# A change to a kernel

A Trainium2 kernel in raw Bass. Each change is traced through the code before it is run; then its result is given, and at the end why.

## The inputs

From the reference program:

~~~python
D_MODEL = 1024
BATCH = 1
SEQ = 128
DEPTH = 1
DEC_BATCH = 1
DEC_SEQ = 2048
PAST_LEN = 256
GRID_W = 64
MIX_WIDTH = D_MODEL
POOL_WINDOWS = (2, 4, 8, 16)
POOL_WIDTH = MIX_WIDTH // 4
POOL_GROUP = POOL_WIDTH // len(POOL_WINDOWS)
ATTN_WIDTH = MIX_WIDTH - POOL_WIDTH
N_HEADS = 6
HEAD_DIM = ATTN_WIDTH // (2 * N_HEADS)
V_DIM = 2 * HEAD_DIM
IN_WIDTH = POOL_WIDTH + 3 * ATTN_WIDTH
N_EXPERTS = 16
CAPACITY_FACTOR = 2
D_EXPERT = D_MODEL
ROPE_BASE = 10000.0
EPS = 1e-6
Q_BLOCK = 128
kernel_name = "hybrid_pool_diffattn_ec_moe_diffusion_step"
_drawn_inputs = setup_inputs
def setup_inputs(seed: int = 0) -> dict:
    key = jax.random.key(seed)
    ks = jax.random.split(key, 32)
    f32 = jnp.float32
    nrm = lambda k, shape, s: jax.random.normal(k, shape, f32) * s
    D = D_MODEL
    return {
        "x_prompt": nrm(ks[0], (BATCH, SEQ, D), 1.0),
        "x_sample": nrm(ks[1], (DEC_BATCH, DEC_SEQ, D), 1.0),
        "cache_k": nrm(ks[2], (DEC_BATCH, DEPTH, PAST_LEN, N_HEADS, 2, HEAD_DIM), 1.0),
        "cache_v": nrm(ks[3], (DEC_BATCH, DEPTH, PAST_LEN, N_HEADS, V_DIM), 1.0),
        "c": nrm(ks[4], (DEC_BATCH, D), 1.0),
        "c_ctx": nrm(ks[5], (D,), 1.0),
        "norm1_g": 1.0 + nrm(ks[6], (DEPTH, D), 0.02),
        "norm2_g": 1.0 + nrm(ks[7], (DEPTH, D), 0.02),
        "w_ada": nrm(ks[8], (DEPTH, D, 6 * D), 0.5 * D ** -0.5),
        "b_ada": nrm(ks[9], (DEPTH, 6 * D), 0.02),
        "w_in": nrm(ks[10], (DEPTH, D, IN_WIDTH), D ** -0.5),
        "q_norm_g": 1.0 + nrm(ks[11], (DEPTH, HEAD_DIM), 0.02),
        "k_norm_g": 1.0 + nrm(ks[12], (DEPTH, HEAD_DIM), 0.02),
        "lambda_q1": nrm(ks[13], (DEPTH, HEAD_DIM), 0.1),
        "lambda_k1": nrm(ks[14], (DEPTH, HEAD_DIM), 0.1),
        "lambda_q2": nrm(ks[15], (DEPTH, HEAD_DIM), 0.1),
        "lambda_k2": nrm(ks[16], (DEPTH, HEAD_DIM), 0.1),
        "subln_g": 1.0 + nrm(ks[17], (DEPTH, V_DIM), 0.02),
        "w_pool": nrm(ks[18], (DEPTH, len(POOL_WINDOWS), POOL_GROUP, POOL_GROUP), POOL_GROUP ** -0.5),
        "pool_scale": 1.0 + nrm(ks[19], (DEPTH, POOL_WIDTH), 0.1),
        "w_out": nrm(ks[20], (DEPTH, MIX_WIDTH, D), MIX_WIDTH ** -0.5),
        "w_router": nrm(ks[21], (DEPTH, D, N_EXPERTS), D ** -0.5),
        "w_gate": nrm(ks[22], (DEPTH, N_EXPERTS, D, D_EXPERT), D ** -0.5),
        "w_up": nrm(ks[23], (DEPTH, N_EXPERTS, D, D_EXPERT), D ** -0.5),
        "w_down": nrm(ks[24], (DEPTH, N_EXPERTS, D_EXPERT, D), D_EXPERT ** -0.5),
    }
def setup_inputs(seed=0):
    import zlib
    import numpy as np
    out = dict(_drawn_inputs(seed))
    spreads = {}
    factors = {'cache_k': 6.348,
     'cache_v': 5.296,
     'norm1_g': 2.875,
     'norm2_g': 8.0,
     'q_norm_g': 8.0,
     'k_norm_g': 3.16,
     'lambda_q1': 8.0,
     'lambda_k1': 8.0,
     'lambda_q2': 8.0,
     'lambda_k2': 8.0,
     'subln_g': 8.0,
     'pool_scale': 4.328}
    for name, (base, spread) in spreads.items():
        noise = np.random.default_rng([zlib.crc32(name.encode()), seed]).standard_normal(out[name].shape)
        drawn = base * np.exp(spread * noise) if base else spread * noise
        out[name] = __import__('jax').numpy.asarray(drawn.astype(out[name].dtype))
    for name, factor in factors.items():
        out[name] = (out[name] * factor).astype(out[name].dtype)
    return out
~~~

## The kernel

This version passes the check below. Parts that the changes do not touch are left out, as marked.

~~~python
from contextlib import ExitStack
import numpy as np
import concourse.bass as bass
from concourse import mybir
F32 = mybir.dt.float32
F32R = mybir.dt.float32r
BF16 = mybir.dt.bfloat16
U32 = mybir.dt.uint32
ALU = mybir.AluOpType
ACT = mybir.ActivationFunctionType
AX = mybir.AxisListType.X
P = 128
D = 1024
KD = D // P
T = 2048
TP = 128
NS = T // P
NT = NS + 1
PAST = 256
NPAST = PAST // P
H = 6
HD = 64
POOL = 256
WINDOWS = (2, 4, 8, 16)
KEYS = PAST + T
# ... lines 26 to 32 left out
PAD = 8
# ... lines 34 to 40 left out
def clear_spent(pool, sems):
    for s in sems:
        pool.sem_clear(s)
class Bag:
    pass
class Slot:
    def __init__(self, h, i, j=None, odd=0, first=None):
        self.h, self.j, self.odd, self.first = h, j, odd, first
        self.i = i if j is None else first + 2 * j + odd
        ref = i if j is None else first + odd
        self.par = parity(h, ref)
        self.prev_par = 1 - self.par if ref or h >= 2 else 0
        self.zero = j is None and i == 0
        self.front, self.back, self.qkv, self.kq = kinds(h, ref)
# ... lines 55 to 73 left out
class Event:
    def __init__(self, sem, per, par=None, sync=None):
        self.sem, self.par, self.sync = sem, par, sync
        self.per, self.start, total = {}, {}, 0
        for step in all_steps():
# ... lines 79 to 90 left out
    def wait(self, eng, s, k=0):
        value = self.before(s) + k
        if isinstance(value, int):
            if value > 0:
                eng.wait_ge(self.sem, value)
        else:
            assert self.start[(s.h, s.first + s.odd)] + k > 0
            eng.wait_ge(self.sem, value)
# ... lines 99 to 106 stand in the diff
    with eng.Fori(0, (NS - 1 - first) // 2) as j:
# ... lines 108 to 111 left out
def stage_heads(nc, g, io, outs, held):
    GROUPS = ((0, 1024), (1024, KEYS))
    LAST_GROUPS = ((0, 1024), (1024, 2048), (2048, KEYS))
    BLOCKS = KEYS // P
    TGROUPS = [[0, 1]] + [list(range(b, b + 4)) for b in range(2, BLOCKS, 4)]
    W3 = 3 * P
    JOBS, LATE, SPAN = NS + 2, NS - 2, 2 * P + 2 * PAD
    sems = []
# ... lines 120 to 127 stand in the diff
            return sems[-1]
# ... lines 129 to 148 stand in the diff
        rot = sb("rot", [P, 4, HD])
        parts = sb("parts", [P, 4, 2, HD])
# ... lines 151 to 155 left out
        qTp_lent = lent("qTp_lent", 8 * P)
        qTp = sb("qTp", [P, 2, 4 * P], F32R)
# ... lines 158 to 163 stand in the diff
        cat = sb("cat_h", [P, 2, 2, P], F32R)
# ... lines 165 to 191 left out
        inv_w = sb("inv_w", [P, 2])
# ... lines 193 to 199 stand in the diff
        slabs = [x.rearrange("p (k n) -> p k n", k=KD) for x in (e_lent[:, 0:4096], e_lent[:, 4096:8192], kT_lent[:, 0:4096], hT_lent)]
        LP = T + 2 * PAD
# ... lines 202 to 204 left out
        xt = kT_lent[:, 4608:8704].rearrange("p (r d) -> p r d", r=4)
# ... lines 206 to 212 stand in the diff
        g1row = qT_lent
        gains = qTp_lent[:, 0:4 * HD].rearrange("p (u v c) -> p u v c", u=2, v=2)
        w_blk = ep
        p_tok = kTp_lent.rearrange("p (a n) -> p a n", a=2)
        picker = vp
# ... lines 218 to 223 stand in the diff
        slab2 = w_lent[:, 0:4096].rearrange("p (r k n) -> p r k n", r=2, k=KD)
        mod2 = w_lent[:, 4096:4096 + 1024]
        bias2 = w_lent[:, 5120:5120 + 1024]
# ... lines 227 to 233 stand in the diff
            return {"sample": 2 * len(LAST_GROUPS if h == H else GROUPS), "prompt": 2, None: 0}[front]
# ... lines 235 to 240 left out
        s_ready = event("s_ready", on_groups)
# ... lines 242 to 244 left out
        exp_done = event("exp_done", on_groups)
# ... lines 246 to 248 left out
        aT_ready, pv_part = event("aT_ready", on_back(5, 1)), event("pv_part", on_back(5, 1))
        aT_act = event("aT_act", lambda h, i, front, back, qkv, kq: {"sample": 5 if h == H else 4, "prompt": 1, None: 0}[back])
        aT_dve = event("aT_dve", lambda h, i, front, back, qkv, kq: 1 if back == "sample" and h < H else 0)
        o_done, o_sq_done, oms_done, orr_done, on_done, oT_ready, o_hi, o_lo = (
            event(n, on_back(1, 1)) for n in ("o_done", "o_sq_done", "oms_done", "orr_done", "on_done", "oT_ready", "o_hi", "o_lo"))
        cat_saved = [event(f"cat_saved{q}", on_back(16, 16), q) for q in range(2)]
        qkv_ready, qk_copied, v_copied = (event(n, on_qkv(1)) for n in ("qkv_ready", "qk_copied", "v_copied"))
# ... lines 256 to 262 left out
        slab_in = [sem(f"slab_in{q}") for q in range(4)]
# ... lines 264 to 270 stand in the diff
        hT_saved = [sem(f"hT_saved{q}") for q in range(2)]
# ... lines 272 to 278 left out
        pool_saved = [sem(f"pool_saved{q}") for q in range(2)]
        LATE_SAVED = 16 * (LATE // 2 + NS - LATE)
        ms_done, r4_done = event("ms4_done", on_kq(1)), event("r4_done", on_kq(1))
        sq_done = event("sq_done", on_kq(4))
        qkn_done, cos_done, rot_done, lo_done = (event(n, on_kq(1)) for n in ("qkn_done", "cos_done", "rot_done", "qk_lo"))
# ... lines 284 to 288 left out
        w_in, w_hi, w_lo = sem("w_in_h"), sem("w_hi"), sem("w_lo")
# ... lines 290 to 292 left out
        spent, g.spent = g.spent, sems
# ... lines 294 to 298 left out
        def pieces(s):
# ... lines 300 to 305 stand in the diff
            return ps_s[:, KEYS + P:KEYS + P + 64] if late(s) else ps_m[:, 0:64]
# ... lines 307 to 325 left out
        def _(sp):
# ... lines 327 to 417 left out
            with nc.allow_non_contiguous_dma(reason="1024 small constants"):
                sp.dma_start(c_raw[:, 0, :], io["c"].rearrange("b (k p) -> p (b k)", p=P)).then_inc(c_in, 16)
                sp.dma_start(c_raw[:, 1, :], io["c_ctx"].rearrange("(k p) -> p k", p=P)).then_inc(c_in, 16)
            for n in range(4):
                load_slab(n)
            sp.wait_ge(blk_zero, 2)
# ... lines 424 to 430 stand in the diff
            for n, name in enumerate(("lambda_q1", "lambda_k1", "lambda_q2", "lambda_k2")):
                sp.dma_start(parts[:, n, 0, :], io[name][0].partition_broadcast(P)).then_inc(lam_loaded, 16)
# ... lines 433 to 477 left out
            def load_first_halves(s):
# ... lines 479 to 481 left out
                bias = io["b_ada"][0, 2 * D:MODS].rearrange("(i j c) -> j i c", j=4, c=64)
                for j in range(4):
# ... lines 484 to 489 stand in the diff
                if s.h == 1 and s.zero:
# ... lines 491 to 524 left out
                if t.qkv and not t.zero:
                    cos_done.wait(sp, s, 1 if s.kq else 0)
                    sin_done.wait(sp, s, 2 if s.kq else 0)
# ... lines 528 to 533 stand in the diff
                run_steps(sp, h, body)
            sp.wait_ge(mod2_done.sem, NS + 1)
            rows = g.mod[:, 2 * D:MODS].rearrange("b (i j c) -> j b i c", j=4, c=64)
# ... lines 537 to 548 left out
        def dve_copies(s):
            return 1 if s.back == "sample" and s.h < H else 0
# ... lines 551 to 555 left out
        def _(pe):
# ... lines 557 to 625 left out
            def weighted(s, n):
                head = s.h - 1 if s.back == "sample" else s.h - 2
                blocks = TGROUPS[n] if s.back == "sample" else [0]
                if n == 4 and dve_copies(s):
                    aT_dve.wait(pe, s, 1)
                else:
                    aT_act.wait(pe, s, n + 1)
                if n == 0:
                    qk_copied.wait(pe, s)
# ... lines 635 to 654 stand in the diff
# ... lines 655 to 735 left out
            def project_pool(t):
                pe.wait_ge(x_hi, 2 * (t + 1))
                pe.wait_ge(x_lo, 2 * (t + 1))
# ... lines 739 to 746 stand in the diff
# ... lines 747 to 805 left out
            def late_body(s):
# ... lines 807 to 824 left out
                if late(p):
# ... lines 826 to 840 stand in the diff
# ... lines 841 to 890 left out
        def _(act):
# ... lines 892 to 899 left out
            def exps(s, c, some=slice(None)):
# ... lines 901 to 903 left out
                for n, (lo, hi) in list(enumerate(groups_of(s)))[some]:
# ... lines 905 to 912 left out
                    nc.scalar.activation(out, src, ACT.Exp, bias=negm[:, s.par, c:c + 1], scale=HD ** -0.5,
                                         accum_out=acc).then_inc(exp_done.sem, 1)
# ... lines 915 to 922 stand in the diff
                nc.scalar.activation(ms4[:], sq4[:], ACT.Copy, bias=EPS, scale=1.0 / HD).then_inc(ms_done.sem, 1)
# ... lines 924 to 1043 left out
            def late_body(s):
# ... lines 1045 to 1052 left out
                exps(s, 1, slice(0, 2))
# ... lines 1054 to 1059 stand in the diff
                square_out(s)
# ... lines 1061 to 1101 left out
            nc.scalar.activation(scT32[:, :, 0:2], cT[:], ACT.Silu).then_inc(c_silu, 1)
# ... lines 1103 to 1110 stand in the diff
            high_rows(0)
# ... lines 1112 to 1121 left out
        def _(pool):
# ... lines 1123 to 1164 left out
            def body(s):
                if s.h == H - 1 and s.j is None and s.i == 2:
                    qkv_ready.wait(pool, s)
                    nc.gpsimd.memset(w_lent[:, 4096:6144], 0.0).then_inc(blk_zero, 1)
                if s.h == H - 1 and s.j is None and s.i == NS - 1:
                    pool.wait_ge(past_ready, H)
                    nc.gpsimd.memset(scT_wide, 0.0).then_inc(blk_zero, 1)
                if s.kq:
                    rsqrt_kq(s)
                    rotate(s)
                if s.back:
# ... lines 1176 to 1181 stand in the diff
            nc.gpsimd.memset(g.ident[:], 0.0).then_inc(g.consts, 1)
# ... lines 1183 to 1200 left out
        def _(dve):
# ... lines 1202 to 1245 left out
            def negate(s, c):
# ... lines 1247 to 1254 left out
                else:
                    ins = nc.vector.tensor_scalar(out, mx[:, c, 2:3], mxc[:, c:c + 1], -HD ** -0.5, ALU.max, ALU.mult)
# ... lines 1257 to 1264 stand in the diff
                sin_done.wait(dve, s)
# ... lines 1266 to 1552 left out
            for n in range(4):
                mod_rows(n)
                if n >= 2:
# ... lines 1556 to 1558 left out
                    nc.vector.tensor_tensor(g1row[:, half], mod[:, 512 * n:512 * n + 512], g1row[:, half],
# ... lines 1560 to 1567 stand in the diff
# ... lines 1568 to 1589 left out
def stage_output(nc, g, io, outs, held):
    LOOP_FROM, LOOP_PAIRS = 3, 6
    sems = []
    with ExitStack() as ctx:
        def sb(name, shape, dt=F32):
            return ctx.enter_context(nc.sbuf_tensor(name, shape, dt))
# ... lines 1596 to 1609 stand in the diff
# ... lines 1610 to 1617 left out
# ... lines 1618 to 1624 stand in the diff
# ... lines 1625 to 1628 left out
# ... lines 1629 to 1634 stand in the diff
# ... lines 1635 to 1640 left out
        spent, g.spent = g.spent, sems
        block = ctx.enter_context(nc.Block())
        @block.sync
        def _(sp):
            def hold(sem_, value):
                wait_positive(sp, sem_, value)
                if not isinstance(value, int):
                    sp.sem_inc(passed, 1)
            def tile_of(t):
# ... lines 1650 to 1656 stand in the diff
                src = io["x_prompt"][0] if prompt else io["x_sample"][0].rearrange("(t p) d -> t p d", p=P)[
# ... lines 1658 to 1667 left out
            def body(t, par, prompt, before):
                if not isinstance(t, int):
                    load_cat(t + 1, 1 - par)
                    load_x(t + 1, 1 - par, 0)
                elif 0 < t < NT - 1:
                    load_cat(t + 1, 1 - par)
                    load_x(t + 1, 1 - par, int(t + 1 == NS))
                if isinstance(t, int) and t == 1:
                    for n in range(3):
                        load_row(1, n, gate_in)
                store(t, par, prompt, before)
# ... lines 1679 to 1691 stand in the diff
# ... lines 1692 to 1698 left out
        def _(pe):
            def turn(t, par):
                wait_positive(pe, h2_done, t + 1)
                wait_positive(pe, h2T_done, 2 * t)
                for half in range(2):
                    for k in range(4 * half, 4 * half + 4):
                        mm = nc.tensor.transpose(ps_t[:, half, (k % 4) * P:(k % 4) * P + P], h2[:, par, k * P:k * P + P],
                                                 g.ident[:])
                    mm.then_inc(h2T_ready, 1)
# ... lines 1708 to 1717 left out
# ... lines 1718 to 1731 stand in the diff
                mm.then_inc(y_ready, 1)
                if not (isinstance(t, int) and t == 0):
                    logits(t - 1, 1 - par)
            run_tiles(pe, body)
            turn(NT - 1, 0)
# ... lines 1737 to 1746 stand in the diff
# ... lines 1747 to 1759 left out
            def body(t, par, prompt, before):
# ... lines 1761 to 1765 left out
# ... lines 1766 to 1772 stand in the diff
                nc.vector.tensor_tensor(x1[:, par, :], x1[:, par, :], xt[:, par, :], ALU.add).then_inc(x1_done, 1)
# ... lines 1774 to 1786 left out
                nc.vector.tensor_tensor(h2[:, par, :], h2[:, par, :], rows[:, prompt, 1, :], ALU.add).then_inc(h2_done, 1)
            run_tiles(dve, body)
# ... lines 1789 to 1797 stand in the diff
# ... lines 1798 to 1804 left out
            def body(t, par, prompt, before):
                if not (isinstance(t, int) and t == 0):
                    copies(t - 1)
                    exponentials(t - 1)
                wait_positive(act, x1_done, t + 1)
                wait_positive(act, ss_done, t)
                wait_positive(act, ms_done, t)
                nc.scalar.activation(junk[:], x1[:, par, :], ACT.Square, accum_out=ss[:, par:par + 1]).then_inc(ss_done, 1)
# ... lines 1813 to 1816 left out
        def _(pool):
            def body(t, par, prompt, before):
                wait_positive(pool, ms_done, t + 1)
                wait_positive(pool, scaled, t - 1)
                nc.gpsimd.tensor_tensor(rinv[:, par:par + 1], ms[:, par:par + 1], g.nhalf[:, 0:1],
# ... lines 1822 to 1828 stand in the diff
    g.h2p = ctx.enter_context(nc.sbuf_tensor("h2_prompt", [P, D], F32))
    g.gate2 = ctx.enter_context(nc.sbuf_tensor("gate2", [P, 2, D], F32))
    g.raw_in = [ctx.enter_context(nc.semaphore(f"raw_in{q}")) for q in range(RAW)]
    g.w_hi, g.w_lo, g.h2p_in, g.gate2_in = (
        ctx.enter_context(nc.semaphore(n)) for n in ("e_whi", "e_wlo", "h2p_in", "gate2_in"))
# ... lines 1834 to 1837 left out
def stage_select(nc, g, io, held):
    ROUNDS, STEPS, SIGNED, LIFT = 10, 8, 1024, 2.0 ** 100
    sems = []
    with ExitStack() as ctx:
        def sb(name, shape, dt=F32):
            return ctx.enter_context(nc.sbuf_tensor(name, shape, dt))
        def sem(name):
            sems.append(held.enter_context(nc.semaphore(name)))
            return sems[-1]
# ... lines 1847 to 1878 left out
        spread, turned, turned_s, turned_p, made_lanes = (sem(n) for n in ("spread", "sel_turned", "sel_act", "sel_dve", "made_lanes"))
        tried, judged, found_digit, th_ready, counted = (sem(n) for n in ("tried", "judged", "found_digit", "th_ready", "counted"))
        odd_made, bound_made, lift_done, tallied, halved = (
            sem(n) for n in ("odd_made", "bound_made", "lift_done", "tallied", "halved"))
        step, ranks, iotas, low_part = sem("sel_step"), sem("ranks"), sem("iotas"), sem("low_part")
        RATIO = CAP // CAPP
        spent, g.spent = g.spent, sems
# ... lines 1886 to 1897 left out
        def _(dve):
# ... lines 1899 to 1921 left out
            for n in range(2):
                dve.wait_ge(turned_s, n + 1)
                nc.vector.tensor_scalar(odd[:, 512 * n:512 * n + 512].bitcast(U32), affT[:, 512 * n:512 * n + 512].bitcast(U32),
                                        1, None, ALU.bitwise_or).then_inc(odd_made, 1)
            dve.wait_ge(turned, 4)
# ... lines 1927 to 1933 stand in the diff
# ... lines 1934 to 1953 left out
                if shared:
                    nc.vector.scalar_tensor_tensor(bound[:], digit[:], offset[:, 1:2], cand[:], ALU.bitwise_or,
                                                   ALU.bitwise_or).then_inc(bound_made, 1)
# ... lines 1957 to 1965 stand in the diff
            wide_done = made[0]
# ... lines 1967 to 2001 left out
        def _(pool):
# ... lines 2003 to 2007 left out
# ... lines 2008 to 2024 stand in the diff
# ... lines 2025 to 2027 left out
# ... lines 2028 to 2033 stand in the diff
                act.wait_ge(turned, n + 1)
                src = ps_w[:, n, :] if n < 4 else ps_rp[:, 0:P]
                nc.scalar.copy(affT[:, 512 * n:min(512 * n + 512, NT * P)], src).then_inc(turned_s, 1)
            for r in range(ROUNDS - 1):
# ... lines 2038 to 2045 left out
                if s < EARLY:
# ... lines 2047 to 2049 left out
                    sl = slice(1024 * second, 1024 * second + 1024)
# ... lines 2051 to 2058 left out
            def turn(n):
                pe.wait_ge(spread, n // 2 + 1 if n < 4 else 2)
                for t in range(4 * n, min(4 * n + 4, NT)):
                    at = (t % 4) * P
                    mm = nc.tensor.transpose(ps_w[:, n, at:at + P] if n < 4 else ps_rp[:, 0:P],
                                             wide[:, t].rearrange("p k e -> p (k e)"), g.ident[:])
                mm.then_inc(turned, 1)
# ... lines 2066 to 2088 left out
def stage_experts(nc, g, io, outs):
# ... lines 2090 to 2092 left out
    with ExitStack() as ctx:
        def sb(name, shape, dt=F32):
            return ctx.enter_context(nc.sbuf_tensor(name, shape, dt))
        def sem(name):
            sems.append(ctx.enter_context(nc.semaphore(name)))
            return sems[-1]
        raw, w, h2p, gate2 = g.raw, g.ew, g.h2p, g.gate2
# ... lines 2100 to 2121 left out
        raw_in, w_hi, w_lo, h2p_in, gate2_in = g.raw_in, g.w_hi, g.w_lo, g.h2p_in, g.gate2_in
# ... lines 2123 to 2151 left out
            def body(e, before, more):
                for s in range(0 if before else RAW, SLABS):
                    if not before and s == RAW:
                        sp.wait_ge(gathered, 32)
                    n = SLABS * e + s
                    wait_positive(sp, w_lo, n - RAW + 1)
                    if not isinstance(e, int):
                        sp.sem_inc(passed, 1)
                    sp.dma_start(raw[:, s % RAW, :].rearrange("p (k n) -> p k n", n=256), slab_source(io, e, s)
                                 ).then_inc(raw_in[s % RAW], 16)
# ... lines 2162 to 2189 left out
            def body(e, before, more):
                if more:
                    gather(e + 1)
                scatter(e, more)
# ... lines 2194 to 2218 left out
            def turn(e, p):
                if p == 0:
                    wait_positive(pe, gathered, 32 * e + 32)
                    wait_positive(pe, found_done, 2 * e + 2)
                bank = turned_at(e, p)
                wait_positive(pe, xT_lo, 0 if isinstance(e, int) and e == 0 else PAIRS * e + p)
                for m in range(2):
                    at = (2 * p + m) * P
                    for n in range(2):
                        mm = nc.tensor.transpose(bank[:, m, n * P:n * P + P], xg[:, n, at:at + P], g.ident[:])
                mm.then_inc(xT_ready, 1)
# ... lines 2230 to 2464 left out
def build(nc, io, outs, stop=None):
    g = Bag()
    g.mod = nc.dram_tensor("mod_d", (2, MODS), F32).ap()
    g.hT = nc.dram_tensor("hT_d", (NT, P, 2 * KD * P), F32).ap()
    g.cat = nc.dram_tensor("cat_d", (NT, P, KD, 2, P), F32).ap()
# ... lines 2470 to 2472 left out
        def sb(name, shape, dt=F32):
            return ctx.enter_context(nc.sbuf_tensor(name, shape, dt))
# ... lines 2475 to 2477 left out
        g.spent = []
# ... lines 2479 to 2485 left out
        g.vals = sb("vals", [P, NT, NE, 5], BF16)
# ... lines 2487 to 2496 left out
    half = HD // 2
# ... lines 2498 to 2509 left out
    for w, width in enumerate(WINDOWS):
        rows = slice(64 * (w % 2), 64 * (w % 2) + 64)
# ... lines 2512 to 2529 left out
    io = {name: nc.dram_tensor(name, a.shape, F32, kind="ExternalInput").ap() for name, a in arrays.items()}
# ... lines 2531 to 2534 left out
~~~

## The check

Each version is built for the chip and then run in the instruction-level simulator with its race detector on. The run must end, and the outputs must be finite and agree with the reference within bounds. A version can fail by a data race, a semaphore race, a deadlock, NaN or inf, wrong values, a read of memory that it has not written, or a refusal by the build. The simulator fills memory that was never written with NaN and refuses most reads of bytes that still belong to an earlier tile.

## Change 1, to the kernel above

~~~diff
--- before.py
+++ after.py
@@ -99,8 +99,15 @@
             if self.sync and eng is self.sync[0]:
                 eng.sem_inc(self.sync[1], 1)
 PIECES_FROM, PIECES = 3, 12
+SPLIT_FROM, LOWS, KS_AHEAD = 4, 4, 4
+def aligned(address):
+    return -(-address // 32) * 32
 PIECE = KD * 3 * P // PIECES
 def run_steps(eng, h, body):
+    if h == H:
+        for i in range(NT):
+            body(Slot(h, i))
+        return
     first = PIECES_FROM + (2 if h <= 1 else 0)
     for i in range(first):
         body(Slot(h, i))
@@ -120,8 +127,8 @@
     with ExitStack() as ctx:
         def sb(name, shape, dt=F32):
             return ctx.enter_context(nc.sbuf_tensor(name, shape, dt))
-        def lent(name, width):
-            with nc.sbuf_tensor(name, [P, width], F32) as x:
+        def lent(name, width, dt=F32):
+            with nc.sbuf_tensor(name, [P, width], dt) as x:
                 return x[:]
         def sem(name):
             sems.append(held.enter_context(nc.semaphore(name)))
@@ -129,20 +136,26 @@
         sync_passed = sem("sync_passed")
         def event(name, per, par=None):
             return Event(sem(name), per, par, (nc.sync, sync_passed))
+        g.home = {"kT": aligned(nc.sbuf_base)}
         kT_lent = lent("kT_lent", 4 * KEYS)
         kT = sb("kT", [P, 2, 2, KEYS], F32R)
         kTp_lent = lent("kTp_lent", 4 * P)
         kTp = sb("kTp", [P, 2, 2, P], F32R)
+        g.home["v"] = aligned(nc.sbuf_base)
+        v_rounded = lent("v_rounded", 2 * BLOCKS * P, F32R)
         v = sb("v", [P, 2, BLOCKS, P])
         vp = sb("vp", [P, 2, P])
+        g.home["w_raw"] = aligned(nc.sbuf_base)
+        w_raw_rounded = lent("w_raw_rounded", KD * W3, F32R)
         w_raw = sb("w_raw", [P, KD, 3, P])
+        g.home["w"] = aligned(nc.sbuf_base)
         w_lent = lent("w_lent", 4 * KD * W3)
         w = sb("w", [P, 2, 2, KD, W3], F32R)
+        g.home["hT"] = aligned(nc.sbuf_base)
         hT_lent = lent("hT_lent", 4 * KD * P)
         hT = sb("hT", [P, 2, 2, KD, P], F32R)
         tab = sb("tab", [P, 2, 2, 4, HD])
         qk = sb("qk", [P, 4, HD])
-        qk2 = sb("qk2", [P, 4, HD])
         qkn = sb("qkn", [P, 4, HD])
         cosp = sb("cosp", [P, 4, HD])
         sinp = sb("sinp", [P, 4, HD])
@@ -158,6 +171,7 @@
         e = sb("e", [P, 2, 2, KEYS])
         ep = sb("ep", [P, 2, P])
         aT = sb("aT", [P, 2, 4 * P])
+        aT_fifth = sb("aT_fifth", [P, 4 * P])
         o = sb("o", [P, P])
         o_sq = sb("o_sq", [P, P])
         on = sb("on", [P, P])
@@ -193,7 +207,6 @@
         edge = sb("edge", [P, 2, 2, PAD])
         pscale = sb("pscale", [P, 2])
         pTp = sb("pTp", [P, 2, TP + 2 * PAD])
-        sums_prompt = sb("sums_prompt", [P, 2, TP + 2 * PAD])
         pooled_prompt = sb("pooled_prompt", [P, 2, P])
         e_lent = e[:].rearrange("p a b k -> p (a b k)")
         other = W3 * KD * 2
@@ -206,7 +219,7 @@
         wp = w[:].rearrange("p a l k n -> p (a l k n)")[:, other:other + 4096].rearrange("p (l k n) -> p l k n", l=2, k=KD)
         mod = w_lent[:, other + 4096:other + 6144]
         scT32 = cosp[:].rearrange("p j d -> p (j d)").rearrange("p (k c) -> p k c", k=KD)
-        quarter = qk2[:, 0, 0:32]
+        quarter = sinp[:, 0, 0:32]
         rows_p = w_lent[:, other + 4096:other + 6144].rearrange("p (v d) -> p v d", v=2)
         rows_s = v[:].rearrange("p a b c -> p (a b c)")[:, BLOCKS * P:BLOCKS * P + 2 * D].rearrange("p (v d) -> p v d", v=2)
         wp_raw = v[:].rearrange("p a b c -> p (a b c)")[:, NPAST * P:NPAST * P + KD * POOL].rearrange("p (k n) -> p k n", k=KD)
@@ -218,6 +231,7 @@
         cat_early = aT[:].rearrange("p a n -> p (a n)").rearrange("p (q t l n) -> p q t l n", q=2, t=2, l=2)
         late_at = kT_lent[:, 2 * KEYS:4 * KEYS]
         pooled_early = e_lent[:, 0:512].rearrange("p (q n) -> p q n", q=2)
+        sums_prompt = aT_fifth[:, 0:2 * (TP + 2 * PAD)].rearrange("p (s n) -> p s n", s=2)
         sums_early = e_lent[:, 512:512 + 2 * SPAN].rearrange("p (s n) -> p s n", s=2)
         sums_late = late_at[:, 3072:3072 + 2 * SPAN].rearrange("p (s n) -> p s n", s=2)
         scT_wide = past_parts[:].rearrange("p t c l d -> p (t c l d)")[:, 0:256].rearrange("p (k c) -> p k c", k=KD)
@@ -227,7 +241,27 @@
         ps_s = ctx.enter_context(nc.psum_tensor("ps_s", [P, 5 * 512], F32))
         ps_t = ctx.enter_context(nc.psum_tensor("ps_t", [P, 2, 512], F32))
         ps_m = ctx.enter_context(nc.psum_tensor("ps_m", [P, 512], F32))
+        g.y_first = ps_s[:, 0:D].rearrange("p (f n) -> p f n", f=2)
         qT_dram = nc.dram_tensor("qT_d", (2, NS, P, 2 * P), F32).ap()
+        def wo_slice(n):
+            if n < 6:
+                return w[:].rearrange("p a l k n -> p (a l k n)")[:, other + D * n:other + D * n + D]
+            if n < 10:
+                return hT[:].rearrange("p a l k c -> p (a l k c)")[:, D * (n - 6):D * (n - 6) + D]
+            if n < 13:
+                return w_raw_rounded[:, D * (n - 10):D * (n - 10) + D]
+            at = 2 * KEYS - 3 * D + D * (n - 13)
+            return kT[:].rearrange("p h c n -> p (h c n)")[:, at:at + D]
+        def raw_slice(n):
+            if n < 10:
+                return hT_lent[:, D * (n - 6):D * (n - 6) + D]
+            if n < 13:
+                return w_raw[:].rearrange("p k c n -> p (k c n)")[:, D * (n - 10):D * (n - 10) + D]
+            at = 2 * KEYS - 3 * D + D * (n - 13)
+            return kT_lent[:, at:at + D]
+        g.wo = [[wo_slice(KD * b + k) for k in range(KD)] for b in range(2)]
+        wo_raw = [raw_slice(KD + k) for k in range(KD)]
+        g.cat_first = v_rounded[:, 0:KD * 2 * P].rearrange("p (k l n) -> p k l n", k=KD, l=2)
         def on_front(n_s, n_p):
             return lambda h, i, front, back, qkv, kq: {"sample": n_s, "prompt": n_p, None: 0}[front]
         def on_groups(h, i, front, back, qkv, kq):
@@ -264,7 +298,7 @@
         ada_done, mod_done, a_row, picked = (sem(n) for n in ("ada_done", "mod_done", "a_row", "picked"))
         rows_ready, rows_copied, pads_zero = sem("rows_ready"), sem("rows_copied"), sem("pads_zero")
         rows_p_ready, rows_p_copied = sem("rows_p_ready"), sem("rows_p_copied")
-        wp_in, wp_hi, wp_lo = sem("wp_in"), sem("wp_hi"), sem("wp_lo")
+        side_in, side_hi, side_lo = sem("side_in"), sem("side_hi"), sem("side_lo")
         x_in = [sem(f"x_in{q}") for q in range(4)]
         ss_done, msx_done, rinv_done, xs_done = (sem(n) for n in ("ss_done", "msx_done", "rinv_done", "xs_done"))
         xT_ready, x_hi, x_lo = sem("xT_ready"), sem("x_hi"), sem("x_lo")
@@ -300,6 +334,8 @@
             return (s.j is not None or PIECES_FROM <= s.i < NS - 1) and 1 <= s.h < H - 1
         def piece_of(s):
             return s.i - PIECES_FROM
+        def split_of(s):
+            return s.i - SPLIT_FROM if s.h == H and SPLIT_FROM <= s.i < SPLIT_FROM + KD else None
         def out_at(s):
             return ps_s[:, KEYS:KEYS + P] if late(s) else ps_t[:, 0, 2 * P:3 * P]
         def mod_at(s):
@@ -424,7 +460,7 @@
             sp.dma_start(mod[0:2], io["b_ada"][0, 0:2 * D].partition_broadcast(2)).then_inc(b_in, 16)
             load_x(0)
             sp.dma_start(g1row, io["norm1_g"][0].partition_broadcast(P)).then_inc(g1_in, 16)
-            sp.dma_start(wp_raw, io["w_in"][0].rearrange("(k p) n -> p k n", p=P)[:, :, 0:POOL]).then_inc(wp_in, 16)
+            sp.dma_start(wp_raw, io["w_in"][0].rearrange("(k p) n -> p k n", p=P)[:, :, 0:POOL]).then_inc(side_in, 16)
             load_x(1)
             load_weights(0)
             load_x(2)
@@ -484,6 +520,21 @@
                     for b in range(2):
                         dst = bias2[32 * j + b:32 * j + b + 1].rearrange("p (i c) -> p i c", c=64)
                         sp.dma_start(dst, bias[j:j + 1]).then_inc(mod2_in, 16)
+            def load_out(s):
+                qkv_ready.wait(sp, s)
+                s_ready.wait(sp, s)
+                for k in range(KD):
+                    sp.dma_start(wo_raw[k], io["w_out"][0, k * P:k * P + P, :]).then_inc(side_in, 16)
+            def load_first_rows(s):
+                first = Slot(H, 1)
+                sp.wait_ge(side_in, 16 + 16 * KD)
+                cat_saved[first.par].wait(sp, first, 16)
+                cat_saved[1 - first.par].wait(sp, first)
+                sp.wait_ge(pool_saved[0], LATE_SAVED)
+                sp.wait_ge(pool_saved[1], 16 * (LATE // 2))
+                pv_part.wait(sp, s)
+                sp.dma_start(g.cat_first.bitcast(F32).rearrange("p k l n -> p (k l n)"),
+                             g.cat[0].rearrange("p k l c -> p (k l c)")).then_inc(side_in, 16)
             def body(s):
                 if s.zero and s.h < H:
                     load_past(s.h)
@@ -528,6 +579,10 @@
                     load_tab(t)
                 if s.h == H - 1 and s.j is None and s.i == 2:
                     load_first_halves(s)
+                if s.h == H and s.i == 2:
+                    load_out(s)
+                if s.h == H and s.i == NS - 1:
+                    load_first_rows(s)
             for t in range(NT):
                 first_pass(Slot(0, t))
             for h in range(1, H + 1):
@@ -635,20 +690,23 @@
                     v_copied.wait(pe, s)
                     mod2_done.wait(pe, s)
                     o_done.wait(pe, s)
+                turned = aT_fifth[:] if n == 4 and dve_copies(s) else aT[:, n % 2]
                 for m, b in enumerate(blocks):
                     vals = v[:, head % 2, b, :] if s.back == "sample" else vp[:, head % 2, :]
                     last = BLOCKS - 1 if s.back == "sample" else 0
-                    mm = nc.tensor.matmul(ps_m[:, 0:P], aT[:, n % 2, m * P:m * P + P], vals, start=(b == 0),
+                    mm = nc.tensor.matmul(ps_m[:, 0:P], turned[:, m * P:m * P + P], vals, start=(b == 0),
                                           stop=(b == last))
                 mm.then_inc(pv_part.sem, 1)
             def attention_back(s):
                 if s.front != "sample":
                     turn(s, 0)
                 turn(s, 1)
-                for n in range(5):
+                for n in range(2):
                     weighted(s, n)
-                    if n + 2 < 5:
-                        turn(s, n + 2)
+                    turn(s, n + 2)
+                turn(s, 4)
+                for n in range(2, 5):
+                    weighted(s, n)
             def project(s, ks):
                 if ks[0] == 0:
                     if s.h:
@@ -739,8 +797,8 @@
                 if t:
                     pe.wait_ge(p_copied, t)
                 else:
-                    pe.wait_ge(wp_hi, 1)
-                    pe.wait_ge(wp_lo, 1)
+                    pe.wait_ge(side_hi, 1)
+                    pe.wait_ge(side_lo, 1)
                 for k in range(KD):
                     for a, b in ((0, 0), (0, 1), (1, 0)):
                         mm = nc.tensor.matmul(ps_s[:, 2048:2048 + POOL], hT[:, t % 2, a, k, :], wp[:, b, k, :],
@@ -826,15 +884,28 @@
                     mx_part.wait(pe, s, 2 * maxima_of(s))
                     turn_out(p)
                 turn(s, 3)
+            def first_rows(k):
+                for a, b in ((0, 0), (0, 1), (1, 0)):
+                    for half in range(2):
+                        nc.tensor.matmul(ps_s[:, 512 * half:512 * half + 512], g.cat_first[:, k, a, :],
+                                         g.wo[b][k][:, 512 * half:512 * half + 512], start=(k == 0 and a + b == 0), stop=False)
             def last_body(s):
                 p = previous(s)
                 turn(p, 4)
                 weighted(p, 3)
                 weighted(p, 4)
+                pe.wait_ge(side_in, 16 + 16 * KD + 16)
+                pe.wait_ge(side_hi, 1 + KD)
+                pe.wait_ge(side_lo, 1 + LOWS * KD)
+                exp_done.wait(pe, s)
+                first_rows(0)
                 turn(s, 0)
+                first_rows(1)
                 weighted(s, 0)
                 turn_out(p)
+                first_rows(2)
                 o_lo.wait(pe, s)
+                first_rows(3)
                 turn_out(s)
             def body(s):
                 if late(s):
@@ -915,8 +986,9 @@
             def squares_kq(s):
                 qk_copied.wait(act, s)
                 ms_done.wait(act, s)
+                rot_done.wait(act, s)
                 for j in range(4):
-                    nc.scalar.activation(qk2[:, j, :], qk[:, j, :], ACT.Square,
+                    nc.scalar.activation(cosp[:, j, :], qk[:, j, :], ACT.Square,
                                          accum_out=sq4[:, j:j + 1]).then_inc(sq_done.sem, 1)
                 sq_done.wait(act, s, 4)
                 r4_done.wait(act, s)
@@ -1054,6 +1126,10 @@
                 copy_turned(s, 3)
                 exps(s, 1, slice(2, None))
                 copy_turned(s, 4)
+                if split_of(s) is not None:
+                    k = split_of(s)
+                    act.wait_ge(side_in, 16 + 16 * KD)
+                    nc.scalar.copy(g.wo[0][k], wo_raw[k]).then_inc(side_hi, 1)
             def last_body(s):
                 square_out(previous(s))
                 copy_turned(s, 0)
@@ -1103,8 +1179,8 @@
             nc.scalar.activation(scT[:], cT[:], ACT.Silu).then_inc(c_silu, 1)
             square_rows(0)
             copy_spread(1)
-            act.wait_ge(wp_in, 16)
-            nc.scalar.copy(wp[:, 0], wp_raw).then_inc(wp_hi, 1)
+            act.wait_ge(side_in, 16)
+            nc.scalar.copy(wp[:, 0], wp_raw).then_inc(side_hi, 1)
             square_rows(1)
             copy_spread(0)
             split_rest(0)
@@ -1176,6 +1252,13 @@
                     oms_done.wait(pool, s, 1)
                     on_done.wait(pool, s)
                     nc.gpsimd.tensor_tensor(orr[:], oms[:], g.nhalf[:, 0:1], ALU.pow).then_inc(orr_done.sem, 1)
+                if split_of(s) is not None:
+                    k = split_of(s)
+                    pool.wait_ge(side_hi, 1 + k + 1)
+                    for n in range(LOWS):
+                        sl = slice(D // LOWS * n, D // LOWS * (n + 1))
+                        nc.gpsimd.tensor_tensor(g.wo[1][k][:, sl], wo_raw[k][:, sl],
+                                                g.wo[0][k][:, sl].bitcast(F32), ALU.subtract).then_inc(side_lo, 1)
                 if s.kq:
                     low_kq(s)
             nc.gpsimd.memset(g.nhalf[:], -0.5).then_inc(g.consts, 1)
@@ -1257,8 +1340,8 @@
                 ins.then_inc(negm_done.sem, 1)
             def copy_fifth(s):
                 aT_ready.wait(dve, s, 5)
-                pv_part.wait(dve, s, 3)
-                nc.vector.tensor_copy(aT[:, 0, 0:len(TGROUPS[4]) * P], ps_t[:, 0, 0:len(TGROUPS[4]) * P]).then_inc(aT_dve.sem, 1)
+                pv_part.wait(dve, s)
+                nc.vector.tensor_copy(aT_fifth[:], ps_t[:, 0, :]).then_inc(aT_dve.sem, 1)
             def normal_kq(s):
                 r4_done.wait(dve, s, 1)
                 cos_done.wait(dve, s)
@@ -1560,8 +1643,8 @@
                                             ALU.mult).then_inc(a_row, 1)
             for t in range(2):
                 means(t)
-            dve.wait_ge(wp_hi, 1)
-            nc.vector.tensor_tensor(wp[:, 1], wp_raw, wp[:, 0].bitcast(F32), ALU.subtract).then_inc(wp_lo, 1)
+            dve.wait_ge(side_hi, 1)
+            nc.vector.tensor_tensor(wp[:, 1], wp_raw, wp[:, 0].bitcast(F32), ALU.subtract).then_inc(side_lo, 1)
             scale_rows(0)
             scale_rows(1)
             low_rows(0)
@@ -1596,14 +1679,23 @@
         def sem(name):
             sems.append(held.enter_context(nc.semaphore(name)))
             return sems[-1]
-        w_raw = sb("wo_raw", [P, KD, D])
-        w = sb("wo", [P, 2, KD, D], F32R)
-        rows = sb("mod_rows", [P, 2, 3, D])
-        g2 = sb("g2", [P, D])
-        cat = sb("cat_o", [P, 2, KD, 2, P], F32R)
+        def fill_to(name, address):
+            start = aligned(nc.sbuf_base)
+            assert start <= address
+            if start < address:
+                sb(name, [P, (address - start) // 4])
+            assert aligned(nc.sbuf_base) == address
+        fill_to("wo_in_kT", g.home["kT"] + 4 * 2 * KEYS)
         xt = sb("x_o", [P, 2, D])
         x1 = sb("x1", [P, 2, D])
+        g2 = sb("g2", [P, D])
+        fill_to("free_kT", g.home["v"])
+        sb("cat_first", [P, KD * 2 * P])
         h2 = sb("h2", [P, 2, D])
+        fill_to("wo_in_raw", g.home["w"])
+        rows = sb("mod_rows", [P, 2, 3, D])
+        fill_to("wo_in_w", g.home["hT"] + 4 * 4 * KD * P)
+        cat = [g.cat_first, sb("cat_second", [P, KD, 2, P], F32R)[:]]
         h2T = sb("h2T", [P, KD, P])
         junk = sb("junk_o", [P, D])
         w_router = sb("w_router_sb", [P, KD, NE])
@@ -1618,7 +1710,6 @@
         ps_y = ctx.enter_context(nc.psum_tensor("ps_y", [P, 2, 2, 512], F32))
         ps_t = ctx.enter_context(nc.psum_tensor("o_ps_t", [P, 2, 512], F32))
         ps_l = ctx.enter_context(nc.psum_tensor("ps_l", [P, 512], F32))
-        wraw_in, whi, wlo = [sem(f"wo_in{k}") for k in range(KD)], sem("wo_hi"), sem("wo_lo")
         gate_in, rows_in, rows_made = sem("gate_in"), sem("rows_in"), sem("rows_made")
         cat_in, x_in = [sem("cat_in0"), sem("cat_in1")], [sem("xo_in0"), sem("xo_in1")]
         x1_saved, h2_saved = [sem("x1_saved0"), sem("x1_saved1")], [sem("h2_saved0"), sem("h2_saved1")]
@@ -1629,6 +1720,8 @@
         lmax_done, nmax_done, lexp_done, lrec_done, aff_done = (
             sem(n) for n in ("lmax_done", "nmax_done", "lexp_done", "lrec_done", "aff_done"))
         passed = sem("o_sync_passed")
+        def y_of(t, par):
+            return g.y_first if isinstance(t, int) and t == 0 else ps_y[:, par]
         def run_tiles(eng, body):
             for t in range(LOOP_FROM):
                 body(t, t % 2, 0, t // 2)
@@ -1650,7 +1743,7 @@
                 return bass.ds(t, 1)
             def load_cat(t, par):
                 hold(y_ready, t - 1)
-                sp.dma_start(cat[:, par].bitcast(F32).rearrange("p k l c -> p (k l c)"),
+                sp.dma_start(cat[par].bitcast(F32).rearrange("p k l c -> p (k l c)"),
                              g.cat[tile_of(t)].rearrange("o p k l c -> (o p) (k l c)")).then_inc(cat_in[par], 16)
             def load_x(t, par, prompt):
                 hold(x1_done, t - 1)
@@ -1679,13 +1772,10 @@
             def load_row(b, n, landed):
                 at = (2 + n) * D
                 sp.dma_start(rows[:, b, n, :], g.mod[b, at:at + D].partition_broadcast(P)).then_inc(landed, 16)
-            for k in range(KD):
-                sp.dma_start(w_raw[:, k, :], io["w_out"][0, k * P:k * P + P, :]).then_inc(wraw_in[k], 16)
-                if k == 0:
-                    load_cat(0, 0)
+            sp.sem_inc(cat_in[0], 16)
+            load_cat(1, 1)
             load_row(0, 0, gate_in)
             load_x(0, 0, 0)
-            load_cat(1, 1)
             sp.dma_start(g2[:], io["norm2_g"][0].partition_broadcast(P)).then_inc(rows_in, 16)
             load_row(0, 2, rows_in)
             sp.dma_start(w_router[:], io["w_router"][0].rearrange("(k p) e -> p k e", p=P)).then_inc(rows_in, 16)
@@ -1718,14 +1808,11 @@
             def body(t, par, prompt, before):
                 wait_positive(pe, cat_in[par], 16 * before + 16)
                 wait_positive(pe, gated, 2 * t - 2)
-                for k in range(KD):
-                    if isinstance(t, int) and t == 0:
-                        pe.wait_ge(whi, k + 1)
-                        pe.wait_ge(wlo, k + 1)
+                for k in range(KS_AHEAD if isinstance(t, int) and t == 0 else 0, KD):
                     for a, b in ((0, 0), (0, 1), (1, 0)):
                         for half in range(2):
-                            mm = nc.tensor.matmul(ps_y[:, par, half, :], cat[:, par, k, a, :],
-                                                  w[:, b, k, 512 * half:512 * half + 512],
+                            mm = nc.tensor.matmul(y_of(t, par)[:, half, :], cat[par][:, k, a, :],
+                                                  g.wo[b][k][:, 512 * half:512 * half + 512],
                                                   start=(k == 0 and a + b == 0), stop=(k == KD - 1 and a == 1))
                     if k == 6 and not (isinstance(t, int) and t == 0):
                         turn(t - 1, 1 - par)
@@ -1737,10 +1824,6 @@
             logits(NT - 1, 0)
         @block.vector
         def _(dve):
-            for k in range(KD):
-                dve.wait_ge(whi, k + 1)
-                nc.vector.tensor_tensor(w[:, 1, k, :], w_raw[:, k, :], w[:, 0, k, :].bitcast(F32),
-                                        ALU.subtract).then_inc(wlo, 1)
             def make_rows(b):
                 dve.wait_ge(gate_in if b else rows_in, 16 * 4)
                 nc.vector.scalar_tensor_tensor(rows[:, b, 2, :], rows[:, b, 2, :], 1.0, g2[:], ALU.add,
@@ -1766,7 +1849,7 @@
                 wait_positive(dve, y_ready, t + 1)
                 for half in range(2):
                     sl = slice(512 * half, 512 * half + 512)
-                    nc.vector.tensor_tensor(x1[:, par, sl], ps_y[:, par, half, :], rows[:, prompt, 0, sl],
+                    nc.vector.tensor_tensor(x1[:, par, sl], y_of(t, par)[:, half, :], rows[:, prompt, 0, sl],
                                             ALU.mult).then_inc(gated, 1)
                 wait_positive(dve, x_in[par], 16 * before + 16)
                 wait_positive(dve, gated, 2 * t + 2)
@@ -1789,9 +1872,6 @@
             softmax(NT - 1)
         @block.scalar
         def _(act):
-            for k in range(KD):
-                act.wait_ge(wraw_in[k], 16)
-                nc.scalar.copy(w[:, 0, k, :], w_raw[:, k, :]).then_inc(whi, 1)
             def exponentials(t):
                 wait_positive(act, nmax_done, t + 1)
                 wait_positive(act, aff_done, t)
@@ -1822,7 +1902,7 @@
                                         ALU.pow).then_inc(rinv_done, 1)
             clear_spent(pool, spent)
             run_tiles(pool, body)
-RAW, RING, EARLY = 4, 3, 3
+RAW, RING, EARLY = 4, 3, 2
 def open_weights(nc, g, ctx):
     g.raw = ctx.enter_context(nc.sbuf_tensor("e_raw", [P, RAW, 2048], F32))
     g.ew = ctx.enter_context(nc.sbuf_tensor("e_w", [P, RING, 2, 2048], F32R))
@@ -1927,7 +2007,6 @@
             nc.vector.tensor_copy(affT[:, 512 * 3:512 * 4], ps_w[:, 3, :]).then_inc(turned_p, 1)
             dve.wait_ge(turned_p, 1)
             dve.wait_ge(turned_s, 4)
-            round_steps = []
             for r in range(ROUNDS):
                 shift = 3 * (ROUNDS - 1 - r)
                 shared = r + 1 < ROUNDS
@@ -1957,9 +2036,6 @@
                     dve.wait_ge(bound_made, r + 2)
                 else:
                     linked(nc.vector.tensor_tensor(cand[:], digit[:], cand[:], ALU.bitwise_or))
-                if r >= 1:
-                    round_steps.append(made[0])
-            g.round_steps = round_steps
             settled()
             linked(nc.vector.tensor_copy(wide[:, 0, :, :].rearrange("p k e -> p (k e)").bitcast(U32), cand[:, 0:1].broadcast_to([P, P])))
             linked(nc.vector.tensor_copy(wide[:, 1, :, :].rearrange("p k e -> p (k e)").bitcast(U32), cand[:, 1:2].broadcast_to([P, P])))
@@ -2008,17 +2084,7 @@
             for n in range(2):
                 nc.gpsimd.affine_select(out=tri[:, n, :], in_=ones[:, n, :], compare_op=ALU.is_gt, fill=0.0, base=0,
                                         pattern=[[1, P]], channel_multiplier=-1).then_inc(tri_made, 1)
-            clear_spent(pool, spent)
-            for s in range(EARLY):
-                pool.wait_ge(g.w_hi, s + 1)
-                for n in range(4):
-                    if n % 2 == 0:
-                        pool.wait_ge(step, g.round_steps[2 * s + n // 2])
-                    sl = slice(512 * n, 512 * n + 512)
-                    nc.gpsimd.tensor_tensor(g.ew[:, s, 1, sl], g.raw[:, s, sl], g.ew[:, s, 0, sl].bitcast(F32),
-                                            ALU.subtract).then_inc(low_part, 1)
-                pool.wait_ge(low_part, 4 * s + 4)
-                pool.sem_inc(g.w_lo, 1)
+            pool.wait_ge(odd_made, 2)
             nc.gpsimd.iota(g.slots[:], [[1, CAP]], base=1, channel_multiplier=0,
                            allow_small_or_imprecise_dtypes=True).then_inc(iotas, 1)
             nc.gpsimd.iota(g.vals[:, :, :, 0], [[0, NT], [0, NE]], base=0, channel_multiplier=1,
@@ -2028,6 +2094,16 @@
             nc.gpsimd.memset(g.tile_off[:], 0.0).then_inc(iotas, 1)
             pool.wait_ge(iotas, 4)
             nc.gpsimd.memset(g.tile_off[:, 0:1], float(T)).then_inc(iotas, 1)
+            clear_spent(pool, spent)
+            for s in range(EARLY):
+                pool.wait_ge(g.w_hi, s + 1)
+                for n in range(4):
+                    pool.wait_ge(bound_made, 4 * s + n + 3)
+                    sl = slice(512 * n, 512 * n + 512)
+                    nc.gpsimd.tensor_tensor(g.ew[:, s, 1, sl], g.raw[:, s, sl], g.ew[:, s, 0, sl].bitcast(F32),
+                                            ALU.subtract).then_inc(low_part, 1)
+                pool.wait_ge(low_part, 4 * s + 4)
+                pool.sem_inc(g.w_lo, 1)
         @block.scalar
         def _(act):
             for n in (0, 1, 2, 4):
~~~

### Trace

1. Hunks in order:
- `run_steps` unrolls h == H; `SPLIT_FROM, LOWS, KS_AHEAD` = 4, 4, 4.
- `lent` takes a dtype. `g.home` records the addresses of kT, v, w_raw, w and hT. `v_rounded` and `w_raw_rounded` are aliases.
- `qk2` and the `sums_prompt` tensor go; `aT_fifth` comes; `quarter` moves to `sinp`.
- `g.y_first`, `g.wo`, `wo_raw` and `g.cat_first` are views. The `wp_*` semaphores become `side_*`.
- sync: `load_out`, `load_first_rows`. PE: reordered `attention_back`, and `first_rows(0..3)` in `last_body`.
- ACT: squares go into `cosp`; w_out high parts. Pool: low parts. DVE: `copy_fifth`.
- stage_output: `fill_to` layout, `cat` list, tile 0 starts at k = 4, weight loading and splitting removed.
- stage_select: EARLY 3 to 2, low parts paced by `bound_made`, iotas moved before the clear.

2. Layout in floats. kT 9216 + kTp 512 = 9728, then v. v 4608 + vp 256 = 4864, then w_raw 3072, w 12288, hT 4096. In stage_output, `fill_to` covers kT[0] (4608); xt 2048 + x1 2048 + g2 1024 = 5120, reaching 9728, exactly v. `cat_first` 2048 + h2 2048 = 4096, under 4864, and the fill covers w_raw. rows takes 6144, exactly the first half of w; the fill covers the rest of w and all of hT. All of these products are multiples of 32 bytes, so the asserts hold if the stage starts no higher than the end of kT[0]. In heads, 512 floats are added and 256 + 288 removed, so space shrinks.

3. Slices. `other` = 384·8·2 = 6144. `g.wo[0]`: k 0..5 in w 6144..12288, k 6 and 7 in hT 0..2048. `g.wo[1]`: two in hT 2048..4096, three in w_raw 0..3072, three in kT 1536..4608. No two overlap and none touches `rows`, `h2` or `xt`. `wo_raw[k]` is the same bytes as `g.wo[1][k]`, and the subtract is elementwise over itself with one index, so in-place is sound.

4. Are those bytes dead at (H, 2)? `load_out` waits `qkv_ready.wait(sp, s)` and `s_ready.wait(sp, s)`, so all earlier projections and scores have finished. Projections read w and hT, and the splitting of `w_raw` precedes them. With back head h − 1 = 5 at h = 6, the live key half should be 1, and kT[0] belongs to head 4. `slab2`, `mod2` and `bias2` occupy w_lent 0..6144, below `other`. The ACT write of `g.wo[0]` follows `act.wait_ge(side_in, 16 + 16 * KD)`, which comes after those waits.

5. Counts. `side_in`: 16 for the pool weights, 8·16 gives 144, and the cat load gives 160. That cat load is issued only after sync itself waits for 144, so no later DMA can fill in for an unfinished one. `side_hi`: 1 + 8 = 9. `side_lo`: 1 + 4·8 = 33. PE waits 160, 9, 33. Pool at k waits k + 2: 2 at the first, 9 at the last; ACT has given that. Splits fall on i = 4..11, all inside the unrolled NT = 17 steps.

6. `load_first_rows` at (H, 15) writes v floats 0..2047, all inside v[:, 0]. Head 5 uses v[:, 1] and the prompt uses `vp`; earlier readers end before `pv_part.wait(sp, s)`. For DRAM tile 0 it waits both `cat_saved` parities, including + 16 for Slot(H, 1), and both `pool_saved` semaphores, at 144 and 112. Could sync wait on something behind PE's `last_body`? `pv_part` before (H, 15) is met while PE runs its steps, prior to the tail. No cycle.

7. `first_rows` writes ps_s columns 0..1023, banks 0 and 1. Could ACT still be reading scores there? `exp_done.wait(pe, s)` precedes it, and exponentials follow the maxima that DVE reads. `out_at` and `mod_at` begin at 2304, bank 4. `start` is set once per bank at k = 0, a + b = 0; the rest accumulate. The Trainium skill's PSUM page says a start clears its whole bank × quadrants, and here each half owns its bank.

8. Carrying over. Tile 0 in stage_output runs k = 4..7 into `g.y_first` with start false, and the bits set in the earlier stage remain. `ps_y` is the first PSUM tensor printed there, as `ps_s` is in heads, so `ps_y[:, 0]` should be the same banks; tile 1 uses the other pair. Tile 2 waits gated ≥ 2, after DVE read tile 0. `sp.sem_inc(cat_in[0], 16)` stands in for the first load; the next on that parity waits y_ready ≥ 1, after PE used `cat_first`. The three product terms and their order are unchanged.

9. `attention_back` becomes w0 t2 w1 t3 t4 w2 w3 w4. Group 4 has four blocks (14..17), 512 columns, matching `aT_fifth[:]` and `ps_t[:, 0, :]`. `pv_part.wait(dve, s)` asks for all of the previous step, whose last part read `aT_fifth`. `weighted` reads it after aT_dve + 1. Turn 4 needs bank 0 emptied of group 2, which ACT copies into aT[:, 0] after the first weighted part; that has already been issued, so no circle. At h = H `dve_copies` is false and aT is used as before.

10. `sums_prompt` inside `aT_fifth` needs 288 of 512 floats. Is the prompt's pooling over before the first `copy_fifth`? Its lines are left out.

11. ACT now writes the squares into `cosp`. `rot_done.wait(act, s)` puts this after the previous step's rotation. The next cosp write needs qkn, which needs r4, ms and these squares, so the write after is ordered too. ACT's wait needs only earlier-step work. `quarter` in `sinp`: formerly in qk2, overwritten at the first squares; sinp's first rotation write comes later still.

12. stage_select. bound_made reaches 10 (`r + 2` at r = 8). Pool waits 4s + n + 3: 3 at the start, 10 at s = 1, n = 3; exactly available. `odd_made` gets its 2 from the printed DVE loop. The w_hi waits stop at 2, matching EARLY; the ACT loop's details are left out, but it tests `s < EARLY`.

13. New operands: Pool works only in SBUF, `wo` operands are written through F32R views, and matmul widths are 512. All legal.

14. The riskiest access is `first_rows` into banks 0 and 1 during the tail, closed by `exp_done.wait(pe, s)`; next is the cat load into v, closed by `pv_part` and the save counts. Left-out pooling lines and addresses keep some doubt. The forecast is a pass.

Verdict before the run: it passes the check (chance of passing: 77 in 100).

### Result

The version passed the check. It also gave the right result on a Trainium2 chip.

## Why change 1 passed

A near version read memory that it had not written, or went out of bounds:

~~~text
RuntimeError: Attempt to read data for psum tensor ps_y (id: 4) accessed memory that's potentially conflicting with
  - ps_s (line 241, 
~~~

From that version to this one:

~~~diff
--- before.py
+++ after.py
@@ -242,4 +242,5 @@
         ps_t = ctx.enter_context(nc.psum_tensor("ps_t", [P, 2, 512], F32))
         ps_m = ctx.enter_context(nc.psum_tensor("ps_m", [P, 512], F32))
+        g.y_first = ps_s[:, 0:D].rearrange("p (f n) -> p f n", f=2)
         qT_dram = nc.dram_tensor("qT_d", (2, NS, P, 2 * P), F32).ap()
         def wo_slice(n):
@@ -1720,4 +1721,6 @@
             sem(n) for n in ("lmax_done", "nmax_done", "lexp_done", "lrec_done", "aff_done"))
         passed = sem("o_sync_passed")
+        def y_of(t, par):
+            return g.y_first if isinstance(t, int) and t == 0 else ps_y[:, par]
         def run_tiles(eng, body):
             for t in range(LOOP_FROM):
@@ -1809,5 +1812,5 @@
                     for a, b in ((0, 0), (0, 1), (1, 0)):
                         for half in range(2):
-                            mm = nc.tensor.matmul(ps_y[:, par, half, :], cat[par][:, k, a, :],
+                            mm = nc.tensor.matmul(y_of(t, par)[:, half, :], cat[par][:, k, a, :],
                                                   g.wo[b][k][:, 512 * half:512 * half + 512],
                                                   start=(k == 0 and a + b == 0), stop=(k == KD - 1 and a == 1))
@@ -1847,5 +1850,5 @@
                 for half in range(2):
                     sl = slice(512 * half, 512 * half + 512)
-                    nc.vector.tensor_tensor(x1[:, par, sl], ps_y[:, par, half, :], rows[:, prompt, 0, sl],
+                    nc.vector.tensor_tensor(x1[:, par, sl], y_of(t, par)[:, half, :], rows[:, prompt, 0, sl],
                                             ALU.mult).then_inc(gated, 1)
                 wait_positive(dve, x_in[par], 16 * before + 16)
~~~

The easiest break is the accumulation carried across two stages. In `last_body`, `first_rows(0)` to `first_rows(3)` put k = 0..3 of tile 0's output product into columns 0..1023 of `ps_s`. In `stage_output`, tile 0 begins at k = `KS_AHEAD` = 4, so `start=(k == 0 and a + b == 0)` is false for all its matmuls and they add to what is there. `g.y_first = ps_s[:, 0:D]...` and `y_of` make those matmuls, and the vector engine's multiply into `x1`, use the tensor under which the first half was written.

The near version used `ps_y[:, par]` for both. Its message says that a read for `ps_y` met memory conflicting with `ps_s`: the bytes still counted as the earlier tensor's. The message names no instruction; likely it is the first matmul at k = 4, whose add reads the old sum. The deciding rule is from the check and the message: the simulator refuses most reads, under a new tensor, of bytes that still belong to an earlier one. Per the Trainium skill's PSUM page, the written bits belong to physical PSUM and tensors on one bank share them, so on a chip the near version might add correctly; not run.

Before `first_rows`, `exp_done.wait(pe, s)` covers the earlier exponentials' reads of scores.

The trace in hindsight. One detail is false: step 7 puts the start of both `out_at` and `mod_at` at 2304, but in `ps_s` `mod_at` begins at `KEYS + P` = 2432; both lie in bank 4, so the conclusion stands. Step 8 decided it: it found that k = 4..7 go to `g.y_first` without a start. Its reasoning, though, rested on physical bits and on "should be the same banks", an inference that would have let the near version through too; it did not say why the name `ps_y` is refused. The message supports the overlap of `ps_y` with `ps_s`. Steps 4, 7, 10 and 12 lean on left-out lines: the dead key half, the score readers, the order of the prompt's pooling, and the scalar engine's early loop. The passing run settles those doubts for this build, and the chip run gave the right result. Recounted sums hold: 160, 9 and 33 for the side semaphores, 10 for `bound_made`.

To carry over. When a change carries a partial PSUM sum from one stage into the next, check that the later accumulating matmuls and the final read use the tensor that wrote the first part, because equal banks under a new tensor are refused by this checker.
